# A change to a kernel

A Trainium2 kernel in raw Bass. Each change is traced through the code before it is run; then its result is given, and at the end why.

## The inputs

From the reference program:

~~~python
D_MODEL = 1024
BATCH = 1
SEQ = 256
DEPTH = 2
N_META = 16
ATT_BLOCK = 128
ATT_HEADS = 16
ATT_HEAD_DIM = 64
DN_HEADS = 8
DN_HEAD_DIM = 128
DN_CONV = 4
DN_CHUNK = 64
FFN_DIM = 2816
FFN_CONV = 3
N_ATTN_LAYERS = (DEPTH + 1) // 2
N_DN_LAYERS = DEPTH // 2
ATT_HD = ATT_HEADS * ATT_HEAD_DIM
DN_HD = DN_HEADS * DN_HEAD_DIM
ATT_IN = 4 * ATT_HD + ATT_HEADS
DN_IN = 4 * DN_HD + 2 * DN_HEADS
EPS = 1e-6
NEG = -1e30
N_A = DEPTH // 2
N_B = DEPTH - N_A
H_A = 16
NOPE_A = 64
ROPE_A = 32
V_A = 64
Q_LORA = 768
KV_LORA = 256
WIDTH_A = H_A * V_A
QBLOCK = 128
H_B = 16
HD_B = 64
WIDTH_B = H_B * HD_B
MOBA_BLOCK = 256
MOBA_TOPK = 3
QCHUNK = 8
THETA = 10000.0
LN_EPS = 1e-5
RMS_EPS = 1e-6
ALPHA = (2 * DEPTH) ** 0.25
BETA = (8 * DEPTH) ** (-0.25)
_drawn_inputs = setup_inputs
def setup_inputs(seed=0):
    out = dict(first_inputs(seed))
    for name, value in second_inputs(seed + 1).items():
        if name != "x":
            out[name + "_2"] = value
    return out
def setup_inputs(seed=0):
    import zlib
    import numpy as np
    out = dict(_drawn_inputs(seed))
    spreads = {}
    factors = {'mla_q_norm_2': 8.0, 'mla_kv_norm_2': 8.0}
    for name, (base, spread) in spreads.items():
        noise = np.random.default_rng([zlib.crc32(name.encode()), seed]).standard_normal(out[name].shape)
        drawn = base * np.exp(spread * noise) if base else spread * noise
        out[name] = __import__('jax').numpy.asarray(drawn.astype(out[name].dtype))
    for name, factor in factors.items():
        out[name] = (out[name] * factor).astype(out[name].dtype)
    return out
~~~

## The kernel

This version passes the check below. Parts that the changes do not touch are left out, as marked.

~~~python
from contextlib import ExitStack
import numpy as np
import concourse.bass as bass
from concourse import mybir
F32 = mybir.dt.float32
F32R = mybir.dt.float32r
ALU = mybir.AluOpType
ACT = mybir.ActivationFunctionType
AX = mybir.AxisListType.X
P = 128
D = 1024
KT = D // P
# ... lines 13 to 17 left out
FT = FFN // P
# ... lines 19 to 22 left out
TP = C * NC
# ... lines 24 to 114 left out
CHUNKS = {"attn": [8 * P] * 4, "out": [8 * P] * 4, "up": [8 * P] * 4, "down": [6 * P, 6 * P, 5 * P, 5 * P],
          "mla": [QL * P, QL * P, 2 * KVL * P, 8 * P], "s16": [2 * 16 + 112] * 4, "s64": [2 * 64 + 64] * 4,
          "s128": [2 * P] * 4}
STREAM = [("w_forget", "s16", 1), ("w_attn", "attn", PAIRS), ("w_attn_out", "out", 2), ("w_up0", "up", FT // 2),
          ("w_down0", "down", KT), ("w_beta_a", "s64", 1), ("w_dn", "attn", DNH), ("w_dn_out", "out", 2),
          ("w_up1", "up", FT // 2), ("w_down1", "down", KT), ("w_latent", "out", 2), ("w_k_rope", "s128", 1),
          ("w_mla", "mla", PAIRS), ("w_mla_out", "out", 2), ("w_moba", "attn", PAIRS), ("w_moba_out", "out", 2)]
KIND = {name: kind for name, kind, _ in STREAM}
# ... lines 123 to 134 left out
        before = self.base + self.n
# ... lines 136 to 140 left out
def wait(eng, sem, value):
    if not isinstance(value, int) or value > 0:
        eng.wait_ge(sem, value)
def build(nc, x, table, params, w, out):
# ... lines 145 to 151 left out
    with ctx:
# ... lines 153 to 156 left out
        banks = ctx.enter_context(nc.psum_tensor("banks", [P, 8, 512], F32))
        bank = [banks[:, i, :] for i in range(8)]
# ... lines 159 to 204 left out
        hi_done, lo_done, chunk_used = sem("hi_done"), sem("lo_done"), sem("chunk_used")
# ... lines 206 to 209 left out
        h_ready, m_ready = sem("h_ready"), sem("m_ready")
# ... lines 211 to 302 left out
        out_names = [n for n, kind, _ in STREAM if kind in ("out", "down")]
# ... lines 304 to 306 left out
        def chunk_width(name, q):
            return CHUNKS[KIND[name]][q]
        def split_hi(act, name, u, q):
            n, wd = chunk(name, u, q), chunk_width(name, q)
            act.wait_ge(loaded[q], u * 16 + 16 * (unit0[name] + 1))
            if unit0[name] or not isinstance(u, int) or u:
                act.wait_ge(chunk_used, n - 3)
            nc.scalar.activation(w_hi[:, q, 0:wd], raw[:, q, 0:wd], ACT.Copy).then_inc(hi_done, 1)
        def split_lo(dve, name, u, q):
# ... lines 316 to 319 left out
        def following(name, u):
            if isinstance(u, int) and u == UNITS[name] - 1:
# ... lines 322 to 325 left out
        def product(dst, q, w0, src, k, cols, first, last, m_cols=P):
            c0, c1 = cols
            hi, lo = w_hi[:, q, w0:w0 + m_cols], w_lo[:, q, w0:w0 + m_cols]
            nc.tensor.matmul(dst, hi, src[0][:, k, c0:c1], start=first, stop=False)
            nc.tensor.matmul(dst, hi, src[1][:, k, c0:c1], start=False, stop=False)
            return nc.tensor.matmul(dst, lo, src[0][:, k, c0:c1], start=False, stop=last)
        @block.sync
        def _(sp):
# ... lines 334 to 338 left out
            for name, kind, n in STREAM:
                def load(u):
                    w0 = 0
                    for q in range(4):
                        wd = chunk_width(name, q)
                        if unit0[name] or not isinstance(u, int) or u:
# ... lines 345 to 350 left out
                if name == "w_dn_out":
# ... lines 352 to 413 left out
        def rms_root(act, name, count, cols, dst, where=7, e="rms_row"):
            act.wait_ge(sq_used, sq0[name] + dict(REDUCE)[name])
            n_t = width(cols)
            nc.scalar.activation(dst[:, 0:n_t], bank[where][:, 0:n_t], ACT.Sqrt,
                                 bias=eps[e], scale=float(ROW * ROW) / count).then_inc(root_done, 1)
        def invert_root(dve, name, cols, src, dst):
            dve.wait_ge(root_done, root_no[name])
            nc.vector.reciprocal(dst[:, 0:width(cols)], src[:, 0:width(cols)]).then_inc(inverse_done, 1)
# ... lines 422 to 440 left out
        def x_split_act(act, src, cols, base, ready):
            for j in range(KT):
                act.wait_ge(ready[0], ready[1] + j + 1)
                nc.scalar.activation(x_hi[:, j, cols[0]:cols[1]], src[:, j, cols[0]:cols[1]], ACT.Copy).then_inc(xh_ready, 1)
# ... lines 445 to 471 left out
        def out_part(pe, wname, norm, src, cols, first_wait, mean, j, ks):
            c0, c1 = cols
            if ks[0] == 0:
                if j >= 4:
                    pe.wait_ge(z_ready if mean else sq_ready, (ZB[wname] if mean else sq0[norm]) + j - 3)
                weights_here(pe, wname, j // 4, j % 4)
# ... lines 478 to 483 left out
        def out_add(pe, wname, norm, cols, mean, j):
# ... lines 485 to 488 left out
            pe.wait_ge(z_ready, ZB[wname] + j + 1)
# ... lines 490 to 492 left out
        def tail_pe(pe, f, wname, norm, cols, mean):
# ... lines 494 to 496 left out
            def part(j, k0, k1):
                out_part(pe, wname, norm, o_op, cols, o_wait, mean, j, range(k0, k1))
            def add(j):
                out_add(pe, wname, norm, cols, mean, j)
# ... lines 501 to 513 left out
            for j in range(3):
                part(j, last, KT)
            part(3, 4, KT)
            add(0)
            part(4, 0, KT)
            add(1)
            add(2)
            part(5, 0, KT)
            add(3)
            add(4)
            part(6, 0, KT)
            add(5)
            part(7, 0, KT)
            add(6)
            add(7)
        def out_pe(pe, wname, norm, src, src_tiles, cols, first_wait, mean=False):
            down = src_tiles == FT
            c0, c1 = cols
            def tile(j, jr):
                if not down:
                    out_part(pe, wname, norm, src, cols, first_wait, mean, j, range(KT))
                    return
                if jr >= 2 or not isinstance(j, int):
                    pe.wait_ge(z_ready if mean else sq_ready, (ZB[wname] if mean else sq0[norm]) + j - 1)
                k = 0
                for q in range(4):
                    weights_here(pe, wname, j, q)
                    for t_ in range(chunk_width(wname, q) // P):
                        if isinstance(j, int) and j == 0:
                            first_wait(pe, k)
                        mm = product(bank[4 + jr % 2][:, c0:c1], q, t_ * P, src, k, cols, k == 0, k == src_tiles - 1)
                        k += 1
                    mm.then_inc(chunk_used, 1)
            def add(j, static=None):
                if mean:
                    pe.wait_ge(z_ready, ZB[wname] + j + 1)
                    mm = nc.tensor.matmul(bank[7][:, c0:c1], ones, m[:, j, c0:c1], start=j == 0, stop=j == KT - 1)
                    if j == KT - 1:
                        mm.then_inc(sum_done, 1)
                else:
                    sum_tile(pe, norm, j, KT, cols, static_j=static)
            if down:
                tile(0, 0)
                tile(1, 1)
                add(0)
                with pe.Fori(1, KT // 2) as i:
                    for r in range(2):
                        tile(i * 2 + r, r)
                        add(i * 2 + (r - 1), static=(r - 1) % 2)
                add(KT - 1)
            else:
                for j in range(KT):
                    tile(j, j)
                    if j:
                        add(j - 1)
                add(KT - 1)
        ZB = {"w_mla_out": 0, "w_moba_out": 8}
        def out_tile_done(wname, j):
            if KIND[wname] == "down":
                return chunk(wname, j, 3) + 1
            return chunk(wname, j // 4, j % 4) + 1 if isinstance(j, int) else chunk(wname, 0, 0) + j + 1
        def out_splits(eng, split, wname):
            def step(j):
                if KIND[wname] == "down":
                    f_ = following(wname, j)
                    for q in range(4):
                        split(eng, *f_, q)
                elif isinstance(j, int):
                    f_ = following(wname, j // 4)
                    if f_:
                        split(eng, *f_, j % 4)
            return step
        def out_act(act, wname, norm, cols):
            c0, c1 = cols
            split = out_splits(act, split_hi, wname)
            def tile(j, r):
                dst = bank[4 + r if "down" in wname else j % 4]
                if KIND[wname] == "down":
                    split(j)
                refill_first = KIND[wname] != "down" and j < 4
# ... lines 594 to 604 stand in the diff
            if KIND[wname] == "down":
                with act.Fori(1, KT // 2 - 1) as i:
                    for r in range(2):
                        tile(i * 2 + r, r)
                tile(KT - 2, 0)
                prime(act, norm)
                tile(KT - 1, 1)
            else:
                for j in range(2, KT):
                    if j == KT - 1:
# ... lines 615 to 620 stand in the diff
                with dve.Fori(0, KT - 1) as j:
# ... lines 622 to 628 stand in the diff
            c0, c1 = META, T
            for j in range(KT):
                dve.wait_ge(chunk_used, out_tile_done(wname, j))
                nc.vector.scalar_tensor_tensor(m[:, j, c0:c1], h[:, j, c0:c1], ALPHA, bank[j % 4][:, c0:c1],
                                               ALU.mult, ALU.add).then_inc(z_ready, 1)
                split(j)
            dve.wait_ge(sum_done, n_ln)
            st(nc.vector.tensor_scalar(root2[:, c0:c1], bank[7][:, c0:c1], 1.0 / D, None, ALU.mult))
            st.settle()
            dve.wait_ge(z_ready, ZB[wname] + KT)
            for j in range(KT):
                nc.vector.tensor_tensor(m[:, j, c0:c1], m[:, j, c0:c1], root2[:, c0:c1],
                                        ALU.subtract).then_inc(m_ready, 1)
            invert_root(dve, f"var{n_ln}", (c0, c1), root, rstd)
            dve.wait_ge(m_ready, MB_LN[n_ln] + KT)
            g0 = (n_ln - 1) * KT
            for j in range(KT + 2):
                if j < KT:
                    nc.vector.scalar_tensor_tensor(grouped(m[:, j, c0:c1]), grouped(m[:, j, c0:c1]),
                                                   pr("ln_g")[:, g0 + j:g0 + j + 1], spread_of((c0, c1)),
                                                   ALU.mult, ALU.mult).then_inc(ln_scaled, 1)
                if j >= 2 and n_ln == 1:
                    dve.wait_ge(h_ready, 4 * KT + j - 1)
                    x_split_dve(dve, h, (c0, c1), X_BASE["ln1"], j - 2)
        MB_LN = {1: 4 * KT, 2: 5 * KT}
        def ln_act(act, wname, n_ln):
            c0, c1 = META, T
            split = out_splits(act, split_hi, wname)
            for j in range(KT):
                split(j)
            prime(act, f"var{n_ln}")
            for j in range(KT):
                act.wait_ge(m_ready, MB_LN[n_ln] + j + 1)
                square(act, m[:, j, c0:c1], f"var{n_ln}", j, (c0, c1))
            rms_root(act, f"var{n_ln}", D, (c0, c1), root, where=3, e="ln_row")
            g0 = (n_ln - 1) * KT
            for j in range(KT):
                act.wait_ge(ln_scaled, g0 + j + 1)
                bias = pr("ln_b")[:, g0 + j:g0 + j + 1]
                nc.scalar.activation(h[:, j, c0:c1], m[:, j, c0:c1], ACT.Identity, bias=bias).then_inc(h_ready, 1)
                if n_ln == 1:
                    nc.scalar.activation(x_hi[:, j, c0:c1], m[:, j, c0:c1], ACT.Identity, bias=bias).then_inc(xh_ready, 1)
        SCALE = {0: 0.125, 1: 96 ** -0.5, 2: 0.125}
        def blocks(f):
            return BLK_A if f == 0 else BLK_B
        def span(f):
            return (0, T) if f == 0 else (META, T)
        def s_cols(f):
            at, res = 0, []
            for q0, q1 in blocks(f):
                n = q1 - blocks(f)[0][0]
                res.append((at, at + n))
                at += n
            return res
        def name_of(f):
            return ("w_attn", "w_mla", "w_moba")[f]
        def projected(f, p, which):
            q = {"q": (0, 1, 0), "k": (1, 2, 1), "v": (2, 2, 2), "g": (3, 3, 3)}[which][f]
            return chunk(name_of(f), p, q) + 1
        def pe_project(pe, f, p, aw):
            name = name_of(f)
            g = p + 8 * f
            cols = c0, c1 = span(f)
            src = {s: (q, 0, x_op, 0, KT) for q, s in enumerate("qkvg")}
            if f == 1:
                src = {"q": (0, 0, lat_op, 0, QL), "q1": (1, 0, lat_op, 0, QL), "k": (2, 0, lat_op, QL, KVL),
                       "v": (2, KVL * P, lat_op, QL, KVL), "g": (3, 0, x_op, 0, KT)}
            def feature(s, dst, width=P, part=None):
                q, w0, op, t0, n = src[s]
                weights_here(pe, name, p, q)
                for k in part or range(n):
                    if s == "q" and isinstance(p, int) and p == 0:
                        aw(pe, k)
                    mm = product(dst, q, w0 + k * width, op, t0 + k, cols, k == 0, k == n - 1)
                return mm
            def queries():
                wait(pe, q_ready, g)
                feature("q", bank[0][:, 0:c1 - c0]).then_inc(chunk_used, 1)
            def keys():
                if f == 1:
                    feature("q1", bank[0][:, 256:512]).then_inc(chunk_used, 1)
                wait(pe, k_ready, g)
                if f == 1 and isinstance(p, int) and p == 0:
# ... lines 712 to 729 left out
            def values():
# ... lines 731 to 736 left out
                for b, (b0, b1) in enumerate(blocks(f)):
                    dst = bank[2][:, b * P:(b + 1) * P]
                    for k in range(n):
                        hi, lo = (t_[:, t0 + k, b0:b0 + P] for t_ in op)
                        wk = slice(w0 + k * P, w0 + (k + 1) * P)
                        nc.tensor.matmul(dst, hi, w_hi[:, q, wk], start=k == 0, stop=False)
                        nc.tensor.matmul(dst, hi, w_lo[:, q, wk], start=False, stop=False)
                        mm = nc.tensor.matmul(dst, lo, w_hi[:, q, wk], start=False, stop=k == n - 1)
                mm.then_inc(chunk_used, 1)
            def gates(part=range(KT)):
                if 0 in part:
                    wait(pe, gate_ready, g)
                    if f < 2 and isinstance(p, int) and p == 0:
# ... lines 750 to 761 left out
        def pe_scores(pe, f, p):
# ... lines 763 to 776 left out
            for b, ((q0, q1), (s0, s1)) in enumerate(part):
                for hh in range(2):
                    dst, n = bank[5 - hh][:, s0:s1], s1 - s0
                    r = slice(64 * hh, 64 * hh + 64)
                    if f == 1:
                        mm = nc.tensor.matmul(dst, q_h[:, hh * SEQ + q0 - c0:hh * SEQ + q1 - c0],
                                              (k_n, k_1)[hh][:, 0:n], start=True, stop=True)
                    else:
                        mm = nc.tensor.matmul(dst, q_n[r, q0 - c0:q0 - c0 + P], k_n[r, 0:n], start=f == 2, stop=f == 2 or b == len(part) - 1)
                    if b == len(part) - 1:
                        mm.then_inc(s_done, 1)
        def pe_transposes(pe, f, p):
            g = p + 8 * f
            sc = s_cols(f)
            for hh in range(2):
                pe.wait_ge(p_ready, 2 * g + hh + 1)
                dst = (bank[6], bank[4])[hh]
# ... lines 794 to 797 left out
                for b, k0, k1, at in lay:
                    mm = nc.tensor.transpose(dst[0:P, at:at + P], p_e[0:P, hh, sc[b][0] + k0:sc[b][0] + k1], ident)
                if f == 0:
# ... lines 801 to 803 left out
                    mm = nc.tensor.transpose(dst[0:META, 384:384 + META], p_e[0:META, hh, 0:META], ident[0:META, 0:META])
# ... lines 805 to 820 left out
        def attention_pe(pe, f):
# ... lines 822 to 824 left out
            def step(p):
                first = isinstance(p, int) and p == 0
# ... lines 827 to 856 left out
        def small_pe(pe, name, dst, width):
            for q in range(4):
                weights_here(pe, name, 0, q)
                for t_ in range(2):
# ... lines 861 to 863 left out
                    mm = product(dst, q, t_ * width, x_op, k, (META, T) if name == "w_k_rope" else (0, T),
                                 k == 0, k == KT - 1)
                mm.then_inc(chunk_used, 1)
        def small_splits(eng, split, name):
            f_ = following(name, 0)
            for q in range(4):
                split(eng, *f_, q)
        def attention_act(act, st, f):
            c0, c1 = span(f)
            n = c1 - c0
            def copy_q(p):
# ... lines 875 to 878 left out
                if f == 0:
                    st(nc.scalar.activation(q_raw[:, 0:n], bank[0][:, 0:n], ACT.Copy))
                    nc.scalar.activation(q_sq[:, 0:n], bank[0][:, 0:n], ACT.Square).then_inc(q_copied, 1)
                else:
                    nc.scalar.activation(q_raw[:, 0:n], bank[0][:, 0:n], ACT.Copy).then_inc(q_copied, 1)
            def copy_k(p):
                if f == 1:
                    if not (isinstance(p, int) and p == 0):
                        act.wait_ge(s_done, 2 * (p + 8))
                    act.wait_ge(chunk_used, projected(f, p, "k"))
                    nc.scalar.activation(k_n[0:64, 0:n], bank[1][0:64, 0:n], ACT.Copy)
                    nc.scalar.activation(k_1[64:P, 0:n], bank[1][64:P, 0:n], ACT.Copy).then_inc(k_ready, 1)
                    return
                act.wait_ge(chunk_used, projected(f, p, "k"))
                if f == 0:
                    st(nc.scalar.activation(k_raw[:, 0:n], bank[1][:, 0:n], ACT.Copy))
                    nc.scalar.activation(k_sq[:, 0:n], bank[1][:, 0:n], ACT.Square).then_inc(k_copied, 1)
                else:
                    nc.scalar.activation(k_raw[:, 0:n], bank[1][:, 0:n], ACT.Copy).then_inc(k_copied, 1)
# ... lines 898 to 919 left out
            def pt_copies(p):
                g = p + 8 * f
                for hh in range(2):
                    act.wait_ge(pt_done, 2 * g + hh + 1)
                    src = (bank[6], bank[4])[hh]
                    if f == 0:
                        nc.scalar.activation(pt0[:, hh, 0:META], src[0:META, 384:384 + META], ACT.Copy)
                        if hh:
                            nc.scalar.activation(pt0[:, :, META:T], bank[7][0:META, :].rearrange("p (h t) -> p h t", h=2),
                                                 ACT.Copy)
                    nc.scalar.activation(pt[:, hh, :], src[:, 0:384], ACT.Copy).then_inc(pt_taken, 1)
            def value_rows(p):
                if f != 1:
                    act.wait_ge(chunk_used, projected(f, p, "v"))
                    nc.scalar.activation(v_f[:, 0:n], bank[2][:, 0:n], ACT.Copy).then_inc(vf_ready, 1)
            def value_copy(p):
# ... lines 936 to 940 left out
                if not (isinstance(p, int) and p == 0):
                    act.wait_ge(o_done, g)
                if f == 0:
                    nc.scalar.activation(v_s[0:META, 0, :], bank[2][0:META, 0:P], ACT.Copy)
                    nc.scalar.activation(v_s[:, 1:3, :], bank[2][:, P:3 * P], ACT.Copy).then_inc(v_ready, 1)
                else:
                    nc.scalar.activation(v_s[:, 0:2, :], bank[2][:, 0:2 * P], ACT.Copy).then_inc(v_ready, 1)
# ... lines 948 to 986 left out
        def attention_dve(dve, st, f):
# ... lines 988 to 991 left out
            def maxima(p):
                g = p + 8 * f
                if f == 0 and isinstance(p, int) and p == 0:
# ... lines 995 to 1012 left out
            def norm(p, which):
                g = p + 8 * f
                raw, t_, dst, side, ready, bk = {
                    "q": (q_raw, q_sq, q_n, q_side, q_ready, 0), "k": (k_raw, k_sq, k_n, k_side, k_ready, 1)}[which]
                if f == 1:
                    if which == "q":
                        dve.wait_ge(chunk_used, projected(f, p, "q"))
                        if isinstance(p, int) and p == 0:
# ... lines 1021 to 1028 left out
                if f == 0:
# ... lines 1030 to 1033 left out
                    nc.vector.scalar_tensor_tensor(dst[:, 0:n], raw[:, 0:n], gain, t_sin[:, 0:n], ALU.mult,
# ... lines 1035 to 1040 left out
                st(nc.vector.tensor_tensor(dst[rr, 0:n], raw[rr, 0:n], cos, ALU.mult))
                st.settle()
                nc.vector.tensor_tensor(dst[rr, 0:n], dst[rr, 0:n], t_sin[rr, 0:n], ALU.add).then_inc(ready, 1)
# ... lines 1044 to 1092 left out
            def splits(p, qs):
                for q in qs:
                    split_lo(dve, *following(name_of(f), p), q)
# ... lines 1096 to 1142 left out
        def two_products(pe, name, dsts, cols, x_base):
            for k in range(KT):
                pe.wait_ge(x_ready, x_base + k + 1)
                for q, dst in enumerate(dsts):
                    if k == 0:
                        weights_here(pe, name, 0, q)
                    mm = product(dst, q, k * P, x_op, k, cols, k == 0, k == KT - 1)
                    if k == KT - 1:
                        mm.then_inc(chunk_used, 1)
        def ffn_pe(pe, f):
            cols = c0, c1 = ffn_span(f)
            name = f"w_up{f}"
            def unit(u, sides=(0, 1)):
                for r in sides:
                    g = u * 2 + (r + FT * f)
                    if not (isinstance(u, int) and u == 0 and f == 0):
# ... lines 1159 to 1177 left out
        def ffn_act(act, st, f):
            c0, c1 = ffn_span(f)
            o0 = 0 if f == 0 else META
            def taps(u, r):
                g = u * 2 + (r + FT * f)
                for half, y in ((0, g_y), (1, u_y)):
                    act.wait_ge(chunk_used, chunk(f"w_up{f}", u, 2 * r + half) + 1)
                    if half == 0 and not (isinstance(u, int) and u == 0 and f == 0):
                        act.wait_ge(prod_ready, g - 1)
                    nc.scalar.activation(y[:, r, o0:T], bank[2 * r + half][:, o0:T], ACT.Copy,
                                         scale=conv_w(f, u * 2 + r, half, 2)).then_inc(tap_ready, 1)
            def rest(u, r):
# ... lines 1190 to 1195 left out
                nc.scalar.activation(hid_op[0][:, u * 2 + r, o0:T], hid[:, r, o0:T], ACT.Copy).then_inc(hid_hi_ready, 1)
# ... lines 1197 to 1205 left out
        def ffn_dve(dve, st, f):
            o0 = 0 if f == 0 else META
            def step(u, r):
# ... lines 1209 to 1222 left out
                split_lo(dve, *following(f"w_up{f}", u), 2 * r)
                split_lo(dve, *following(f"w_up{f}", u), 2 * r + 1)
# ... lines 1225 to 1234 left out
        def ffn_pool(pool, f):
            o0 = 0 if f == 0 else META
            def unit(u):
                for r in range(2):
                    g = u * 2 + (r + FT * f)
                    pool.wait_ge(gelu_done, g + 1)
                    if not (isinstance(u, int) and u == 0 and f == 0):
# ... lines 1242 to 1254 left out
        def dn_pe(pe):
            def feature(d, which):
                weights_here(pe, "w_dn", d, which)
                dst = bank[3] if which == 3 else dn_bank(d, which)
                for k in range(KT):
                    mm = product(dst[:, 0:T], which, k * P, x_op, k, (0, T), k == 0, k == KT - 1)
# ... lines 1261 to 1503 left out
            for k in range(KT - 2):
                pe.wait_ge(dn["olo"], k + 1)
                for j in range(4):
                    out_part(pe, "w_dn_out", "post2", o_op, TAIL, None, False, j, [k])
            pe.wait_ge(dn["olo"], KT)
            for j in range(4):
                out_part(pe, "w_dn_out", "post2", o_op, TAIL, None, False, j, [KT - 2, KT - 1])
            def add(j):
                out_add(pe, "w_dn_out", "post2", TAIL, False, j)
            add(0)
            out_part(pe, "w_dn_out", "post2", o_op, TAIL, None, False, 4, range(KT))
            add(1)
            add(2)
            out_part(pe, "w_dn_out", "post2", o_op, TAIL, None, False, 5, range(KT))
            add(3)
            add(4)
            out_part(pe, "w_dn_out", "post2", o_op, TAIL, None, False, 6, range(KT))
            add(5)
            out_part(pe, "w_dn_out", "post2", o_op, TAIL, None, False, 7, range(KT))
# ... lines 1523 to 1527 left out
        def dn_act(act, st):
# ... lines 1529 to 1532 left out
            nc.scalar.activation(bg[0:8, PAD:TP], bank[3][0:8, 0:T], ACT.Copy).then_inc(dn["raw"], 1)
            def tap(d, which, dst):
                act.wait_ge(chunk_used, chunk("w_dn", d, which) + 1)
                nc.scalar.activation(dst[:, d, PAD:TP], dn_bank(d, which)[:, 0:T], ACT.Copy,
# ... lines 1537 to 1543 left out
            def project(d):
# ... lines 1545 to 1553 left out
                if last:
# ... lines 1555 to 1561 left out
                    nc.scalar.activation(o_gate[:, d, :], bank[3][:, 0:T], ACT.Copy).then_inc(dn["gate"], 1)
# ... lines 1563 to 1575 left out
            def gate_columns():
                act.wait_ge(dn["bgt"], 1)
                nc.scalar.activation(bg_t[:], bank[3][0:C, 0:NC * 64], ACT.Copy).then_inc(dn["bgt_out"], 1)
# ... lines 1579 to 1597 left out
            def fixed_operands():
                for c in range(NC):
                    st(nc.scalar.activation(later_r[:, c * C:(c + 1) * C], tb("later"), ACT.Copy))
                st.settle()
                nc.scalar.activation(ident_r[:], tb("ident_c"), ACT.Copy).then_inc(dn["fixed"], 1)
                nc.scalar.activation(gc_neg_r[:], tb("sum_gc")[:, 0:C], ACT.Copy, scale=-1.0).then_inc(dn["fixed"], 1)
                nc.scalar.activation(bg[0:8, PAD:TP], bg[0:8, PAD:TP], ACT.Sigmoid).then_inc(dn["bg"], 1)
            def value_copy(h):
                act.wait_ge(dn["vt"], h + 1)
                nc.scalar.activation(vb_all[:, h, :, :], bank[6 + h % 2][0:C, 0:NC * P], ACT.Copy).then_inc(dn["vt_out"], 1)
            def decays(h):
# ... lines 1609 to 1617 left out
                st(nc.scalar.activation(g_last[:, h, :], e_row[:, h % 2, :].rearrange("p (c t) -> p c t", c=NC)[:, :, C - 1],
                                        ACT.Copy))
            def key_copies(h):
                act.wait_ge(dn["kt"], h + 1)
                act.wait_ge(dn["dec"], h + 1)
                for c in range(NC):
                    nc.scalar.activation(kd_all[:, h, c, :], bank[2][0:C, c * P:(c + 1) * P], ACT.Copy,
# ... lines 1625 to 1638 left out
            nc.scalar.activation(low, bank[3][0:C, 0:NB], ACT.Copy).then_inc(dn["low"], 1)
            last_silus()
            for n in range((LEVELS - 1) * DNH):
                act.wait_ge(dn["t"], n + 1)
                src, dst = by_chunk(bank[4 + n % 2][0:C, 0:TP]), by_chunk((d_in if n >= DNH else d_tr)[:, n % DNH, :])
                if n >= DNH:
                    src, dst = lower(src, n // DNH), lower(dst, n // DNH)
                nc.scalar.activation(dst, src, ACT.Copy).then_inc(dn["d_in"], 1)
                if turn_at(n + 3) is not None:
                    value_copy(turn_at(n + 3))
            for q in (2, 3):
                split_hi(act, "w_dn_out", 0, q)
            for c in range(NC):
                for hd in range(DNH + (1 if c < NC - 1 else 2)):
                    if hd < DNH:
# ... lines 1654 to 1658 left out
                        nc.scalar.activation(u_st[:, hd % 2, :], bank[2 + hd % 2][0:C, 0:P], ACT.Copy,
                                             scale=bg_t[:, c, hd:hd + 1]).then_inc(dn["u_out"], 1)
                    if 1 <= hd <= DNH:
                        g = c * DNH + hd - 1
                        act.wait_ge(dn["o"], g + 1)
                        nc.scalar.activation(o_raw[:, hd - 1, c * C:(c + 1) * C], bank[4 + (hd - 1) % 2][:, 0:C],
                                             ACT.Copy).then_inc(dn["o_out"], 1)
# ... lines 1666 to 1673 left out
            for hd in range(DNH):
                act.wait_ge(dn["onorm"], hd + 1)
                nc.scalar.activation(o_hi[:, hd, TAIL[0]:T], o_gate[:, hd, TAIL[0]:T], ACT.Copy).then_inc(dn["ohi"], 1)
            out_act(act, "w_dn_out", "post2", TAIL)
        def dn_dve(dve, st):
            bb = slice(32, 40)
            small_splits(dve, split_lo, "w_beta_a")
# ... lines 1681 to 1693 left out
            def project(d):
# ... lines 1695 to 1697 left out
                split_lo(dve, *after, 0)
                conv(d, 1, kn_all)
                split_lo(dve, *after, 1)
# ... lines 1701 to 1703 left out
                if not last:
                    split_lo(dve, *after, 2)
                    split_lo(dve, *after, 3)
# ... lines 1707 to 1827 left out
            for c in range(NC):
# ... lines 1829 to 1848 left out
                for hd in range(DNH + (2 if c < NC - 1 else 4)):
# ... lines 1850 to 1853 left out
                    if c == 0 and hd in SPLIT_AT:
                        split_lo(dve, "w_dn_out", 0, 2 + SPLIT_AT.index(hd))
# ... lines 1856 to 1872 left out
            out_dve(dve, "w_dn_out")
# ... lines 1874 to 1898 left out
        def dn_pool(pool):
            pool.wait_ge(chunk_used, chunk("w_dn", DNH - 1, 3) + 1)
            nc.gpsimd.tensor_copy(by_block(inv_b), tb("own_place").unsqueeze(1).to_broadcast([C, DNH * NC, BASE])).then_inc(dn["unit"], 1)
            for n in range(DNH):
# ... lines 1903 to 1905 left out
                split = "p (c b t) -> p c b t"
                blocks_of = tb("own_block").unsqueeze(1).unsqueeze(3).to_broadcast([C, NC, C // BASE, BASE])
                nc.gpsimd.tensor_tensor(x_st[:, n % 4, :].rearrange(split, c=NC, t=BASE), a_tr[:, n, :].rearrange(split, c=NC, t=BASE),
# ... lines 1909 to 1940 left out
        def latent_act(act, st):
            c0, c1 = META, T
            x_split_act(act, h, (c0, c1), X_BASE["post3"], (h_ready, 3 * KT))
            split = out_splits(act, split_hi, "w_latent")
            def tile(j):
                act.wait_ge(chunk_used, out_tile_done("w_latent", j))
                nc.scalar.activation(m[:, j, c0:c1], bank[j % 2][:, c0:c1], ACT.Copy).then_inc(z_lat, 1)
                name, jj = ("lat_q", j) if j < QL else ("lat_kv", j - QL)
                square(act, bank[j % 2][:, c0:c1], name, jj, (c0, c1))
                split(j)
            def high(j):
                act.wait_ge(lat_t, j + 1)
                nc.scalar.activation(lat_op[0][:, j, c0:c1], m[:, j, c0:c1], ACT.Copy).then_inc(lat_hi_ready, 1)
# ... lines 1954 to 1963 left out
            nc.scalar.activation(kr_raw[:], bank[3][:, c0:c1], ACT.Copy).then_inc(kr_seen, 1)
# ... lines 1965 to 1967 left out
        def latent_dve(dve, st):
            c0, c1 = META, T
            split = out_splits(dve, split_lo, "w_latent")
# ... lines 1971 to 1978 left out
            for j in range(QL + 1):
                split(j)
# ... lines 1981 to 1984 left out
            split(KT - 1)
# ... lines 1986 to 1991 left out
            small_splits(dve, split_lo, "w_k_rope")
# ... lines 1993 to 2006 left out
        def _(pe):
# ... lines 2008 to 2013 left out
            tail_pe(pe, 0, "w_attn_out", "post0", FULL, False)
# ... lines 2015 to 2020 left out
            keep_clock(8)
            ffn_pe(pe, 0)
            keep_clock(8)
            spread_pe(pe, "post1")
            keep_clock(18)
            sums_pe(pe, "pre2", KT, FULL)
            keep_clock(8)
            spread_pe(pe, "pre2")
            keep_clock(8)
            pe.wait_ge(tables_in, 16)
            dn_pe(pe)
            keep_clock(8)
            spread_pe(pe, "post2")
            keep_clock(18)
            sums_pe(pe, "pre3", KT, TAIL)
            keep_clock(8)
            spread_pe(pe, "pre3")
            keep_clock(8)
            ffn_pe(pe, 1)
            keep_clock(8)
            spread_pe(pe, "post3")
            keep_clock(24)
            latent_pe(pe)
            attention_pe(pe, 1)
            tail_pe(pe, 1, "w_mla_out", None, LAST, True)
            keep_clock(14)
            sums_pe(pe, "var1", KT, LAST)
            keep_clock(8)
            spread_pe(pe, "var1")
            keep_clock(8)
            attention_pe(pe, 2)
            tail_pe(pe, 2, "w_moba_out", None, LAST, True)
            sums_pe(pe, "var2", KT, LAST)
            spread_pe(pe, "var2")
        @block.scalar
        def _(act):
            st = Steps(act, act_step)
            def constants_and_first_weight():
                act.wait_ge(s_in, 32)
                nc.scalar.activation(ones_r, ones, ACT.Copy).then_inc(ones_ready, 1)
                nc.scalar.activation(sum_gc_r, tb("sum_gc"), ACT.Copy).then_inc(ones_ready, 1)
                prime(act, "pre0")
                for q in range(4):
                    split_hi(act, "w_forget", 0, q)
            pre_norm_act(act, "pre0", FULL, None, constants_and_first_weight)
            small_splits(act, split_hi, "w_forget")
            act.wait_ge(chunk_used, chunk("w_forget", 0, 3) + 1)
            nc.scalar.activation(sp_c[0:16], bank[3][0:16, 0:T], ACT.Identity, bias=pr("b_forget")[0:16]).then_inc(z_known, 1)
            act.wait_ge(z_known, 1)
            st(nc.scalar.activation(sp_a[0:16], sp_c[0:16], ACT.Abs))
            st.settle()
            st(nc.scalar.activation(sp_b[0:16], sp_a[0:16], ACT.Exp, scale=-1.0))
            st.settle()
            nc.scalar.activation(sp_a[0:16], sp_b[0:16], ACT.Ln, bias=ones[0:16, 0:1]).then_inc(ln_done, 1)
            attention_act(act, st, 0)
            out_act(act, "w_attn_out", "post0", FULL)
            pre_norm_act(act, "pre1", FULL, 0)
            ffn_act(act, st, 0)
            pre_norm_act(act, "pre2", FULL, 8)
            dn_act(act, st)
            pre_norm_act(act, "pre3", TAIL, 16)
            ffn_act(act, st, 1)
            latent_act(act, st)
            attention_act(act, st, 1)
            ln_act(act, "w_mla_out", 1)
            attention_act(act, st, 2)
            ln_act(act, "w_moba_out", 2)
        @block.vector
        def _(dve):
            st = Steps(dve, dve_step)
            st(nc.vector.memset(one_row[:], 1.0))
            st(nc.vector.memset(rs[:], 1.0))
            st(nc.vector.memset(mx[:], 0.0))
            st.settle()
            dve.wait_ge(s_in, 32)
            for q in range(4):
                split_lo(dve, "w_forget", 0, q)
            pre_norm_dve(dve, st, "pre0", gains["pre0"], FULL)
            small_splits(dve, split_lo, "w_forget")
            attention_dve(dve, st, 0)
# ... lines 2101 to 2106 stand in the diff
            dve.wait_ge(m_ready, 2 * KT)
            post_norm_dve(dve, st, "post1", gains["post1"], FULL)
            dve.wait_ge(h_ready, 16)
            pre_norm_dve(dve, st, "pre2", gains["pre2"], FULL)
# ... lines 2111 to 2116 stand in the diff
            dve.wait_ge(m_ready, 4 * KT)
            post_norm_dve(dve, st, "post3", gains["post3"], LAST)
            latent_dve(dve, st)
            st(nc.vector.memset(rs[:], 1.0))
            st(nc.vector.memset(mx[:], 0.0))
            st.settle()
            attention_dve(dve, st, 1)
            ln_dve(dve, st, "w_mla_out", 1)
            attention_dve(dve, st, 2)
            ln_dve(dve, st, "w_moba_out", 2)
        @block.gpsimd
        def _(pool):
            ffn_pool(pool, 0)
            pool.wait_ge(chunk_used, chunk("w_down0", KT - 1, 3) + 1)
            nc.gpsimd.memset(bg[:], 0.0)
            nc.gpsimd.memset(g_pad[:], 0.0)
            nc.gpsimd.memset(qd_all[:, :, 0:PAD], 0.0)
            nc.gpsimd.memset(kn_all[:, :, 0:PAD], 0.0)
            nc.gpsimd.memset(v_all[:, :, 0:PAD], 0.0).then_inc(dn["zero"], 1)
            pool.wait_ge(dn["bg"], 2)
            dn_pool(pool)
            ffn_pool(pool, 1)
def lay_out(inp):
    f32 = np.float32
    def cols(wm, c0, n):
        b = wm[:, c0:c0 + n]
        return b.reshape(b.shape[0] // P, P, n).transpose(1, 0, 2).reshape(P, -1)
    def units(lists):
        return np.ascontiguousarray(np.stack([np.concatenate(x, 1) for x in lists])).astype(f32, copy=False)
    def outs(wm):
        return units([[cols(wm, (4 * u + q) * P, P) for q in range(4)] for u in range(2)])
    w = {}
    wa = inp["attn_w_in"][0]
    w["w_attn"] = units([[cols(wa, s * D + p * P, P) for s in range(4)] for p in range(PAIRS)])
    w["w_attn_out"] = outs(inp["attn_w_out"][0])
    wd = inp["dn_w_in"][0]
    w["w_dn"] = units([[cols(wd, s * D + p * P, P) for s in range(4)] for p in range(DNH)])
    w["w_dn_out"] = outs(inp["dn_w_out"][0])
    for f in range(2):
        up, down = inp["ffn_w_up"][f], inp["ffn_w_down"][f]
        w[f"w_up{f}"] = units([[cols(up, half * FFN + (2 * u + r) * P, P) for r in range(2) for half in range(2)]
                               for u in range(FT // 2)])
        w[f"w_down{f}"] = units([[cols(down, j * P, P)] for j in range(KT)])
    wm = inp["mla_w_in_2"][0]
    w["w_latent"] = outs(wm[:, 0:D])
    uq, ukv = inp["mla_w_uq_2"][0], inp["mla_w_ukv_2"][0]
    def gather(wm_, parts):
        return cols(np.concatenate([wm_[:, c:c + n] for c, n in parts], 1), 0, sum(n for _, n in parts))
    w["w_mla"] = units([[
        gather(uq, [(2 * p * 96, 96), (2 * p * 96 + 80, 16), (2 * p * 96 + 64, 16)]),
        gather(uq, [((2 * p + 1) * 96 + 64, 32), ((2 * p + 1) * 96 + 80, 16), ((2 * p + 1) * 96 + 64, 16),
                    ((2 * p + 1) * 96, 64)]),
        gather(ukv, [((2 * p + i) * 128, 64) for i in range(2)]),
        gather(ukv, [((2 * p + i) * 128 + 64, 64) for i in range(2)]),
        cols(wm, D + 32 + p * P, P)] for p in range(PAIRS)])
    w["w_mla_out"] = outs(inp["mla_w_o_2"][0])
    kv, wi = inp["moba_w_kv_2"], inp["moba_w_in_2"][0]
    w["w_moba"] = units([[cols(wi, p * P, P), cols(kv, p * P, P), cols(kv, D + p * P, P), cols(wi, D + p * P, P)]
                         for p in range(PAIRS)])
    w["w_moba_out"] = outs(inp["moba_w_o_2"][0])
    where, width = param_columns()
    par = np.zeros((P, width), f32)
    def put(name, a, r0=0):
        at, n = where[name]
        a = a.reshape(a.shape[0], -1)
        assert a.shape[1] == n, (name, a.shape, n)
        par[r0:r0 + a.shape[0], at:at + n] = a
    for name, src in (("mix_pre", "norm_mix_pre"), ("mix_post", "norm_mix_post"), ("ffn_pre", "norm_ffn_pre"),
                      ("ffn_post", "norm_ffn_post"), ("ln_g", "ln_g_2"), ("ln_b", "ln_b_2")):
        put(name, inp[src].reshape(2, KT, P).transpose(2, 0, 1))
    put("q_gain", np.tile(inp["attn_q_norm"][0], 2)[:, None])
    put("k_gain", np.tile(inp["attn_k_norm"][0], 2)[:, None])
    put("b_forget", inp["attn_b_forget"][0][:, None])
    put("a_log", inp["dn_a_log"][0][:, None], 32)
    put("dt_bias", inp["dn_dt_bias"][0][:, None], 32)
    put("o_gain", inp["dn_o_norm"][0][:, None])
    put("q_lat", inp["mla_q_norm_2"][0].reshape(QL, P).T)
    put("kv_lat", inp["mla_kv_norm_2"][0].reshape(KVL, P).T)
    put("dn_conv", inp["dn_conv"][0].reshape(4, 3, DNH, P).transpose(3, 2, 1, 0))
    put("ffn_conv", inp["ffn_conv"].reshape(2, 3, 2, FT, P).transpose(4, 0, 3, 2, 1))
# ... lines 2197 to 2226 left out
~~~

## The check

Each version is built for the chip and then run in the instruction-level simulator with its race detector on. The run must end, and the outputs must be finite and agree with the reference within bounds. A version can fail by a data race, a semaphore race, a deadlock, NaN or inf, wrong values, a read of memory that it has not written, or a refusal by the build. The simulator fills memory that was never written with NaN and refuses most reads of bytes that still belong to an earlier tile.

## Change 1, to the kernel above

~~~diff
--- before.py
+++ after.py
@@ -594,11 +594,15 @@
                 if refill_first:
                     split(j)
                 act.wait_ge(chunk_used, out_tile_done(wname, j))
-                nc.scalar.activation(m[:, j, c0:c1], dst[:, c0:c1], ACT.Copy).then_inc(m_ready, 1)
                 n = j + sq0[norm]
                 wait(act, sq_used, n - 1)
+                final = isinstance(j, int) and j == KT - 1
+                if not final:
+                    nc.scalar.activation(m[:, j, c0:c1], dst[:, c0:c1], ACT.Copy).then_inc(m_ready, 1)
                 nc.scalar.activation(sq[:, r, c0:c1], dst[:, c0:c1], ACT.Square).then_inc(sq_ready, 1)
-                if KIND[wname] != "down" and not refill_first:
+                if final:
+                    nc.scalar.activation(m[:, j, c0:c1], dst[:, c0:c1], ACT.Copy).then_inc(m_ready, 1)
+                if KIND[wname] != "down" and not refill_first and j < KT - 1:
                     split(j)
             tile(0, 0)
             tile(1, 1)
@@ -615,6 +619,8 @@
                         prime(act, norm)
                     tile(j, j % 2)
             rms_root(act, norm, D, cols, root)
+            if KIND[wname] != "down":
+                split(KT - 1)
         def out_dve(dve, wname):
             split = out_splits(dve, split_lo, wname)
             if KIND[wname] == "down":
@@ -622,7 +628,7 @@
                     split(j)
                 split(KT - 1)
             else:
-                for j in range(KT):
+                for j in range(KT - 1):
                     split(j)
         def ln_dve(dve, st, wname, n_ln):
             split = out_splits(dve, split_lo, wname)
@@ -2101,6 +2107,7 @@
             out_dve(dve, "w_attn_out")
             dve.wait_ge(m_ready, KT)
             post_norm_dve(dve, st, "post0", gains["post0"], FULL)
+            out_splits(dve, split_lo, "w_attn_out")(KT - 1)
             dve.wait_ge(h_ready, 8)
             pre_norm_dve(dve, st, "pre1", gains["pre1"], FULL)
             ffn_dve(dve, st, 0)
@@ -2111,6 +2118,7 @@
             dn_dve(dve, st)
             dve.wait_ge(m_ready, 3 * KT)
             post_norm_dve(dve, st, "post2", gains["post2"], TAIL)
+            out_splits(dve, split_lo, "w_dn_out")(KT - 1)
             dve.wait_ge(h_ready, 24)
             pre_norm_dve(dve, st, "pre3", gains["pre3"], TAIL)
             ffn_dve(dve, st, 1)
~~~

### Trace

1. The hunks in order, without judgement.
 - `out_act.tile`: `wait(act, sq_used, n - 1)` moves above the copy into `m`. For an integer `j == KT - 1` the order becomes Square into `sq` (`sq_ready`), then Copy into `m` (`m_ready`). The trailing `split(j)` is skipped at j = 7. Banks touched: `bank[j % 4]` for out kinds, `bank[4 + r]` for down kinds.
 - After `rms_root` in `out_act`: `split(KT - 1)` for non-down kinds (`w_hi` slot 3, `hi_done`).
 - `out_dve`: the non-down loop stops at j = 6.
 - Vector block, after post0 and after post2: `out_splits(...)(KT - 1)` (`w_lo` slot 3, `lo_done`).

2. Which chunk is the moved split? `step(7)` for an out kind calls `following(wname, 7 // 4)`, which is unit 1 of 2, so the next stream entry at unit 0: `w_up0` after `w_attn_out`, `w_up1` after `w_dn_out`. The slot is `j % 4` = 3. Both the ACT call and the DVE calls use the same helper and the same j. Each chunk is split once on each engine: ACT runs j = 0..6 in tiles and 7 after the root; DVE runs 0..6 in `out_dve` and 7 after `post_norm_dve`. No `None` can arise, since neither weight is last in `STREAM`. In `out_splits`, `step` unpacks `*f_` only under `if f_`.

3. Do the counters stay in order? `hi_done` and `lo_done` count chunks. The next ACT splits come from `ffn_act`, after the moved one, and `pre_norm_act` is called there with `h_base` and no `between`. On DVE the moved call precedes `pre_norm_dve` and `ffn_dve`. The chunk sequence is therefore still 0, 1, 2, 3 on each engine.

4. Is slot 3 free when it is overwritten? `split_hi` waits `chunk_used >= n - 3`. The chunk n - 4 is unit 1, q = 3 of the out weight, which is tile 7, and ACT already waited for `out_tile_done(wname, 7)`. The raw slot cannot be reloaded early by the printed design either: moving the consumer later leaves the reload gated (lines 345 to 350, which hold the gate, are left out). The body of `split_lo` is left out too, but its arguments are unchanged.

5. Can the later splits deadlock? ACT reaches `split(7)` after `rms_root`, which waits `sq_used` for all eight sums. PE produces these in `add(0)`..`add(7)`; the last weight products are those of `part(7, 0, KT)`, which use chunks already split. DVE's post norm waits `root_done`, which ACT posts before `split(7)`. DVE then takes its split after ACT's. PE needs slot 3 of `w_up` only in `ffn_pe`, unit 0, r = 1 half 1, after the pre norm. Before that PE performs sums and spreads. SP may stall at the reload of slot 3, for `w_up` unit 1, but the load of unit 0 needs only the preceding chunk's split, done by tile 3. The tables asked for near `if name == "w_dn_out"` have hidden lines; on the printed order they are not behind the reload of `w_up1` unit 1. No cycle appears.

6. Does the earlier `sq_used` wait create a cycle through `m_ready`? For a middle tile, j = 4: n = 4 + sq0, wait for sq0 + 3, meaning sums 0..2. PE order in `tail_pe` is part(4), add(1), add(2), part(5): all reachable once Squares 0..2 are done. For j = 7: sums 0..5 are needed, and `add(5)` precedes part(7). PE waits on `sq_ready` there; `m_ready` is waited for by DVE only after `out_dve`. For j = 0 the value is sq0 - 1; the helper `wait` drops only a non-positive one. In the down Fori, tile j needs sums up to j - 2; `add(i * 2 + (r - 1))` follows `tile(i * 2 + r, r)` with one tile of lag, so sum j - 2 is issued before tile j. That wait stood before the Square already, so only the Copy is delayed.

7. Is `m` complete when read? `dve.wait_ge(m_ready, KT)` for post0 and `3 * KT` for post2 require the eighth increment, which now rides on the late Copy. All increments there come from ACT in tile order, strict FIFO as the Trainium skill says of this engine (its TensorE page). The values `2 * KT` and `4 * KT` after the down kinds follow the same pattern. The value in `m` is the same Copy from the same bank, which Square does not alter.

8. Does any engine use `sq_ready` as leave to overwrite the bank? `out_part` waits `sq0 + j - 3` for j >= 4: tile 4 waits for Square 0, tile 7 for Square 3. Tiles 0..3 keep Copy before Square, and no tile waits for Square 7 to reuse its bank inside the loop. In the down case tile j waits `sq0 + j - 1`, Square j - 2; tile 7 waits for Square 5, whose Copy came first. Inside the projection the reorder is covered.

9. What PE writes follow Square 7 while Copy 7 may still read bank 3 (out) or bank 5 (down)? The Trainium skill's PSUM page makes a TensorE write beside a ScalarE read in one bank and quadrant a collision.
 - `add(7)` targets bank 7 by the `rms_root` default `where=7`, a different bank.
 - The spread needs the inverse root. DVE waits for all of `m_ready` before `post_norm_dve`, so work PE does on the strength of that norm comes after Copy 7, as do `ffn_pe` and `sums_pe`.
 - `keep_clock(8)` after `ffn_pe(pe, 0)` and after `dn_pe(pe)` runs before the spread and is not known to wait. Its bank is in the lines left out.

10. What can be inferred about that bank? `keep_clock(8)` follows `sums_pe(pe, "var1", ...)`, whose result ACT reads from bank 3 (`where=3`), and it follows the "post" sums, read from bank 7. A fixed scratch bank is thus neither 3 nor 7, which settles the out kinds. For the down kinds bank 5 stays possible in principle: nothing printed excludes it, since old code had finished bank 5 by the last `sq_ready`. No printed line names it, so no finding can rest on it.

11. Neighbours on the engines. After `rms_root` the moved `split_hi` writes `w_hi`, not `root`. On DVE the split reads `raw` and `w_hi` and writes `w_lo`, none of which the norm touches. The primed root function is followed by Square, Copy and Sqrt; the table loads are placed by the build, so a different order costs time only. Operands are unchanged: Square reads PSUM into SBUF `sq[:, r]`, guarded by the `sq_used` wait.

12. Other callers. `ln_act`, `ln_dve` and `latent_act` call `out_splits` themselves over all their tiles and do not use `out_act` or `out_dve`, so no chunk of `w_mla_out`, `w_moba_out` or `w_latent` is lost. For down kinds `split(j)` at tile start still covers j = 7, and `out_dve` keeps `split(KT - 1)` there.

13. Weighing: no certain fault was met. The riskiest new access is the Copy of the last bank after `sq_ready`; `dve.wait_ge(m_ready, ...)` before each post norm closes it against every later dependent PE write, with the unseen `keep_clock` bank the one residue (a possible conflict on bank 5 only). The forecast is a pass.

Verdict before the run: it passes the check (chance of passing: 80 in 100).

### Result

The version passed the check. It also gave the right result on a Trainium2 chip.

## Why change 1 passed

A near version failed with a data race:

~~~text
PsumBankConflict: PSUM bank conflict (core 0): PE WRITE(banks) and the earlier Activation READ(banks) both use PSUM bank 0, partitions 0-31, and nothing orders them: the earlier instruction is Activation instruction #235 and engine PE is only synchronized with Activation instructions through #234.
Prior Instruction I-7507 : ACT Activation out=[dt.float32@m_set:[[2176, 128], [1, 272]]] in=[dt.float32@banks_set:[[4096, 128], [1, 272]], 0, 1, 0] func=ActivationFunctionType.Copy  update:S[m_ready]++1
[cut]
~~~

From that version to this one:

~~~diff
--- before.py
+++ after.py
@@ -597,6 +597,10 @@
                 n = j + sq0[norm]
                 wait(act, sq_used, n - 1)
+                final = isinstance(j, int) and j == KT - 1
+                if not final:
+                    nc.scalar.activation(m[:, j, c0:c1], dst[:, c0:c1], ACT.Copy).then_inc(m_ready, 1)
                 nc.scalar.activation(sq[:, r, c0:c1], dst[:, c0:c1], ACT.Square).then_inc(sq_ready, 1)
-                nc.scalar.activation(m[:, j, c0:c1], dst[:, c0:c1], ACT.Copy).then_inc(m_ready, 1)
+                if final:
+                    nc.scalar.activation(m[:, j, c0:c1], dst[:, c0:c1], ACT.Copy).then_inc(m_ready, 1)
                 if KIND[wname] != "down" and not refill_first and j < KT - 1:
                     split(j)
~~~

The easiest break is the reuse of the projection banks. In `out_act.tile` two ACT instructions read the same bank, a Copy into `m` and a Square into `sq`, and PE's leave to write that bank again is `pe.wait_ge(z_ready if mean else sq_ready, ... + j - 3)` in `out_part`. That semaphore is posted by the Square alone, so the Copy is covered only if it is issued before the Square on ACT.

The passing version keeps that order for every tile but the last: `if not final:` puts the Copy ahead of the Square, and only j = 7 reverses it. No later tile of the loop takes the bank of tile 7, and DVE's wait on `m_ready` (`KT`, `2 * KT`, `3 * KT` or `4 * KT`) stands before each post norm.

The near version put the Copy after the Square for all tiles. For tile 0 (bank 0), `sq_ready` then rose at the Square while the Copy was still to read. Tile 4 writes bank 0 on that signal. The message fits: PE writes bank 0, the prior access is the ACT Copy that updates `m_ready`, #235, and PE is synchronized only through #234, likely the Square. The rule comes from the code and the message; the skill's PSUM page makes the overlap a hardware collision.

The trace in hindsight. Step 8 decided it: tiles 0 to 3 keep Copy before Square, and tile 4 waits for Square 0. Step 9 closes tile 7 through DVE's `m_ready` wait. The result settles the doubt of steps 9 and 10 about the bank of `keep_clock`, in the simulator. Step 10 is right to leave bank 5 open for the down kinds, since `final` holds for the down tile 7 too; its "which settles the out kinds" goes too far, since it rests on a guess that `keep_clock` uses one fixed scratch bank, in lines left out. The last sentence of step 2 holds for the out kinds alone: the down branch of `step` unpacks `*f_` without the test. The waits of step 8 stand a recount: tile 4 waits for `sq0 + 1`, tile 7 for `sq0 + 4`, that is Square 3. Steps 4 and 5 rest partly on left-out lines.

To carry over. When two reads of one PSUM bank share one engine and only one of them posts the semaphore that frees the bank, check for each tile that the posting read is issued last, unless no later write takes that bank on that signal.
